# A change to a kernel

A Trainium2 kernel in raw Bass. Each change is traced through the code before it is run; then its result is given, and at the end why.

## The inputs

From the reference program:

~~~python
D_MODEL = 1024
BATCH = 1
SEQ = 256
DEPTH = 1
SSD_INNER = 2 * D_MODEL
SSD_HEAD_DIM = 64
SSD_HEADS = SSD_INNER // SSD_HEAD_DIM
SSD_GROUPS = 8
SSD_HEADS_PER_GROUP = SSD_HEADS // SSD_GROUPS
SSD_STATE = 128
SSD_CONV = 4
SSD_CHUNK = 128
SSD_CONV_DIM = SSD_INNER + 2 * SSD_GROUPS * SSD_STATE
SC_WIDTH = D_MODEL
SC_KERNEL = 3
N_EXPERTS = 64
TOP_K = 8
N_EXPERT_GROUPS = 8
TOPK_EXPERT_GROUPS = 4
D_EXPERT = 256
ROUTED_SCALE = 2.5
MOE_BLOCK = 128
LN_EPS = 1e-5
RMS_EPS = 1e-5
ALPHA = (2.0 * DEPTH) ** 0.25
BETA = (8.0 * DEPTH) ** -0.25
_IN_SIZES = (SSD_INNER, SSD_CONV_DIM, SSD_HEADS, SC_WIDTH, SC_WIDTH, SC_WIDTH, D_MODEL, D_MODEL)
IN_COLS = int(sum(_IN_SIZES))
IN_SPLITS = [int(v) for v in np.cumsum(_IN_SIZES)[:-1]]
DEPTH_2 = 2
HEAD_DIM = 64
FOX_HEADS = 8
FOX_WIDTH = FOX_HEADS * HEAD_DIM
POOL_GROUPS = 4
POOL_WINDOWS = (2, 4, 8, 16)
POOL_WIDTH = D_MODEL - FOX_WIDTH
POOL_GROUP_DIM = POOL_WIDTH // POOL_GROUPS
Q_BLOCK = 128
DECAY_LORA = 64
def setup_inputs(seed=0):
    out = dict(first_inputs(seed))
    for name, value in second_inputs(seed + 1).items():
        if name != "x":
            out[name + "_2"] = value
    return out
def setup_inputs(seed=0):
    import zlib
    import numpy as np
    out = dict(_drawn_inputs(seed))
    spreads = {}
    factors = {'ssd_conv_b': 8.0,
     'ssd_D': 7.569,
     'ssd_norm_w': 2.861,
     'hy_q_gain_2': 4.024,
     'hy_k_gain_2': 4.089,
     'rw_k_k_2': 6.462,
     'rw_ln_b_2': 6.932}
    for name, (base, spread) in spreads.items():
        noise = np.random.default_rng([zlib.crc32(name.encode()), seed]).standard_normal(out[name].shape)
        drawn = base * np.exp(spread * noise) if base else spread * noise
        out[name] = __import__('jax').numpy.asarray(drawn.astype(out[name].dtype))
    for name, factor in factors.items():
        out[name] = (out[name] * factor).astype(out[name].dtype)
    return out
~~~

## The kernel

This version passes the check below. Parts that the changes do not touch are left out, as marked.

~~~python
from contextlib import ExitStack
import concourse.bass as bass
from concourse import mybir
F32 = mybir.dt.float32
F32R = mybir.dt.float32r
I32 = mybir.dt.int32
ALU = mybir.AluOpType
ACT = mybir.ActivationFunctionType
AX_X = mybir.AxisListType.X
P = 128
T = 256
NT = T // P
D = 1024
KC = D // P
INNER = 2 * D
HEADS = 32
GROUPS = 8
HPG = HEADS // GROUPS
HD = 64
STATE = 128
XBC = INNER + 2 * GROUPS * STATE
EXPERTS = 64
# ... lines 23 to 37 left out
TW = 2048
BANKS = 8
R_BUFS = (3, 14)
TILE_STAGES = [("ada1", 8), ("z", 8), ("xbc", 16), ("sc", 12), ("gates", 8), ("sc_out", 4), ("gate1a", 2), ("gate1b", 2),
               ("ssd_out", 8),
               ("w_o", 4), ("ada2", 8), ("gate2a", 2), ("moe", 3), ("gate2b", 2), ("hy_in", 10), ("hy_out", 4),
               ("ffn0", 3 * (D_FF // F_E)), ("rw_r", 4), ("rw_k", 4), ("rw_v", 4), ("rw_o", 4),
               ("ffn1", 3 * (D_FF // F_E))]
# ... lines 46 to 55 stand in the diff
        out[name] = at
        at += n
    out["end"] = at
# ... lines 59 to 64 left out
UNITS = starts(UNIT_STAGES)
# ... lines 66 to 74 left out
GROUP = 32
# ... lines 76 to 179 left out
def rk(kind, q, i=0):
    return RK[kind, q, i]
ROUTE = starts([("iota", P), ("row", 16), ("part", 1), ("base", EXPERTS)])
ROWS = P * STEPS
OVER_COL = STEPS - FIRST_STEP["mixed"]
# ... lines 185 to 192 left out
def build(nc, a, out, dbg=None):
    with ExitStack() as ctx:
# ... lines 195 to 198 left out
        arena = ctx.enter_context(nc.sbuf_tensor("arena", [P, 16 * TW], F32))
        arena_r = nc.alloc_sbuf_tensor_at("arena_r", [P, (R_BUFS[1] - R_BUFS[0]) * TW], F32R,
                                          offset=arena_at + R_BUFS[0] * TW * 4)
        last_r = nc.alloc_sbuf_tensor_at("last_r", [P, 2, TW], F32R, offset=arena_at + 14 * TW * 4)
        twin_at = (nc.sbuf_base + 31) // 32 * 32
        twin = ctx.enter_context(nc.sbuf_tensor("twin", [P, TW], F32))
        twin_r = nc.alloc_sbuf_tensor_at("twin_r", [P, TW], F32R, offset=twin_at)
        spare_at = (nc.sbuf_base + 31) // 32 * 32
        spare = ctx.enter_context(nc.sbuf_tensor("spare", [P, 2, TW], F32))
        high = nc.alloc_sbuf_tensor_at("high", [P, 2, TW], F32R, offset=spare_at)
        cst = ctx.enter_context(nc.sbuf_tensor("cst", [P, N_CONST], F32))
        small = ctx.enter_context(nc.sbuf_tensor("small", [P, 556], F32))
        ps = ctx.enter_context(nc.psum_tensor("ps", [P, BANKS, 512], F32))
        sems = {}
        def sem(name):
            if name not in sems:
                sems[name] = ctx.enter_context(nc.semaphore(name))
            return sems[name]
        def buf(i, n=1):
            return arena[:, i * TW:(i + n) * TW]
        def rbuf(i, n=1):
            return arena_r[:, (i - R_BUFS[0]) * TW:(i - R_BUFS[0] + n) * TW]
# ... lines 221 to 234 left out
        def sml(name, n, off=0):
            at = small_at[name] + off
            return small[:, at:at + n]
        gates = sml("G", 2 * (EXPERTS + 1))
        ident, le, gt, ones = const("ident"), const("le"), const("gt"), const("ones")
        def bank(stage, i):
            if stage == "moe":
                return BANKS - MOE_BANKS + i % MOE_BANKS
            return (UNITS[stage] + i) % BANKS
        def use(stage, i):
            if stage == "moe":
                return units_in_bank(UNITS["moe"], bank(stage, i)) + i // MOE_BANKS
            moe = len(MOE) // MOE_BANKS if UNITS[stage] >= UNITS["moe"] and bank(stage, i) >= BANKS - MOE_BANKS else 0
# ... lines 248 to 253 stand in the diff
        def filled(mm, stage, i):
            mm.then_inc(sem(f"ps_full{bank(stage, i)}"), 1)
        def full(eng, stage, i):
            eng.wait_ge(sem(f"ps_full{bank(stage, i)}"), use(stage, i) + 1)
        def parts_of(stage, u):
            return gate2_parts if stage == "gate2b" else ada_parts[:, u % 2, :]
        def read(ins, stage, i):
            ins.then_inc(sem(f"ps_read{bank(stage, i)}"), 1)
        def was_read(eng, stage, i):
            eng.wait_ge(sem(f"ps_read{bank(stage, i)}"), use(stage, i) + 1)
# ... lines 264 to 272 left out
        def loaded(pe, stage, i, rounds=0):
            pe.wait_ge(sem(f"w_loaded{slot(stage, i)}"), ((TILES[stage] + i) // SLOTS + 1 + rounds) * 16)
        def used(mm, stage, i):
            mm.then_inc(sem(f"w_used{slot(stage, i)}"), 1)
        def splits(stage, i, rounds=0):
# ... lines 278 to 284 left out
        class Steps:
            def __init__(self, eng, order):
                self.eng, self.order, self.counts = eng, order, {}
            def __call__(self, ins, name=None):
                name = name or self.order
                self.counts[name] = self.counts.get(name, 0) + 1
                ins.then_inc(sem(name), 1)
                self.eng.wait_ge(sem(name), self.counts[name])
            def read(self, ins, stage, i):
                ins.then_inc(sem(f"ps_read{bank(stage, i)}"), 1)
                self.eng.wait_ge(sem(f"ps_read{bank(stage, i)}"), use(stage, i) + 1)
# ... lines 296 to 302 left out
        h_tok = tok(buf(3))
# ... lines 304 to 317 left out
        b14, b15 = buf(14), buf(15)
# ... lines 319 to 339 left out
        rt_scores, biased, picked, gsel, part_no, unit = (pairs_of(b14[:, 128 * i:128 * (i + 1)]) for i in range(6))
# ... lines 341 to 390 left out
        hidT_hi, hidT_lo = (rbuf(5)[:, o:o + 512].rearrange("p (t n) -> p t n", t=NT) for o in (1024, 1536))
        hT_hi, hT_lo = feat(rbuf(4)), feat(rbuf(13))
        y_hi, y_lo = feat(rbuf(9, 2)), feat(rbuf(7, 2))
        scv_hi, scv_lo = feat(rbuf(5)), feat(rbuf(11))
# ... lines 395 to 401 stand in the diff
        v_tok, og = tok(buf(6)[:, 0:D]), tok(buf(6)[:, D:2 * D])
        u_tok = tok(buf(7)[:, 0:D])
# ... lines 404 to 427 left out
        u_rw, yv = tok(buf(7)), tok(b14)
# ... lines 429 to 438 left out
        def p2(name, n, off=0):
            return sml("p2", n, P2[name] + off)
# ... lines 441 to 445 left out
        def _(sp):
# ... lines 447 to 453 left out
            def expert_rows(dst, src, s, landed):
                u = weights_of(s)
                first = sp.value_load(w_at[0:1, u:u + 1], min_val=0, max_val=2 * EXPERTS * P - P)
                sp.dma_start(dst, src[bass.ds(first & (EXPERTS * P - P), P), :],
                             cond=first < EXPERTS * P).then_inc(sem(f"{landed}{s % SETS}"), 16)
            def gate_up(s):
                expert_rows(gu_w[s % SETS], a["moe_gu"], s, "gu_in")
# ... lines 461 to 505 left out
            if dbg:
                for i, (name, ap) in enumerate(dbg):
                    src = {"arena": arena[:], "small": small[:]}[name]
                    sp.dma_start(ap, src).then_inc(sem("dbg"), 16)
                    sp.wait_ge(sem("dbg"), 16 * (i + 1))
        @block.gpsimd
        def _(pool):
# ... lines 513 to 520 left out
            pool.dma_start(b15[:, 616:1128], a["router_w"]).then_inc(sem("params1_in"), 16)
            row(rows1, a["rows1"]).then_inc(sem("params1_in"), 16)
            pool.dma_start(sml("p2", 100), a["p2_params"]).then_inc(sem("params1_in"), 16)
            pool.dma_start(route, a["route"]).then_inc(sem("params1_in"), 16)
            def rest_of_tiles(stage, n, first=0):
                for i in range(first, n):
                    s = slot(stage, i)
                    pool.wait_ge(sem(f"w_hi{s}"), splits(stage, i))
                    pool.tensor_tensor(ring_lo[:, s, :], ring[:, s, :], hi_of(stage, i).bitcast(F32),
                                       ALU.subtract).then_inc(sem(f"w_split{s}"), 1)
# ... lines 531 to 588 left out
            pool.dma_start(b15[:, 768:1024], a["f_w"]).then_inc(sem("hy_params_in"), 16)
            row(b15[:, 64:200], a["rows2"]).then_inc(sem("hy_params_in"), 16)
            pool.dma_start(b15[:, 256:768], a["pool_w"]).then_inc(sem("hy_params_in"), 16)
            pool.dma_start(b14, a["bands"]).then_inc(sem("hy_params_in"), 16)
            all_read(pool, "hy_out", 4)
            pool.dma_start(buf(0, 2)[:, 0:KC * 288], a["lora1"]).then_inc(sem("lora_in"), 16)
            pool.dma_start(buf(1)[:, 512:512 + D], a["lora2"]).then_inc(sem("lora_in"), 16)
            pool.dma_start(b14[:, D:2 * D], a["g2"][0:P, :]).then_inc(sem("lora_in"), 16)
            pool.dma_start(b15[0:32, D:2 * D], a["g2"][P:160, :]).then_inc(sem("lora_in"), 16)
            row(b15[:, 0:D], a["rw_kk_ka"][:, 0:D]).then_inc(sem("kk_in"), 16)
# ... lines 599 to 618 left out
            all_read(pool, "g2", 4)
            pool_step(pool.tensor_tensor(heads(buf(11)), heads(buf(10)), spread(sml("dec", 32), HD), ALU.mult))
            pool_step(pool.tensor_tensor(heads(buf(11)), heads(buf(11)), spread(v_mean, HD), ALU.add))
# ... lines 622 to 629 stand in the diff
            def carry(mm):
                if late:
                    mm.then_inc(sem(late.pop(0)), 1)
                return mm
# ... lines 634 to 636 left out
            def busy_in(stage, unit, count):
                claim(pe, stage, unit)
                busy(pb(stage, unit), count)
            def used_late(stage, i):
                late.append(f"w_used{slot(stage, i)}")
            def split(stage, i, rounds=0):
                pe.wait_ge(sem(f"w_split{slot(stage, i)}"), splits(stage, i, rounds))
            def three(dst, lhs, stage, tile, cols, start, stop):
                hi, lo = lhs
                w, rest = hi_of(stage, tile)[:, cols], ring_lo[:, slot(stage, tile), cols]
                head = pe.matmul(dst, hi, w, start=start, stop=False, skip_group_check=True)
                pe.matmul(dst, hi, rest, start=False, stop=False, skip_group_check=True)
                return head, pe.matmul(dst, lo, w, start=False, stop=stop, skip_group_check=True)
            def product_tok(stage, lhs, unit, tile, ready=None, quarter_ready=None, by_quarter=None):
                for t in range(NT):
                    claim(pe, stage, unit + t)
                for half in range(2):
                    if ready:
                        ready(half)
                    if half or not by_quarter:
                        split(stage, tile + half)
                    for t in range(NT):
                        for k in range(4 * half, 4 * half + 4):
                            if by_quarter and t == half == 0:
                                by_quarter(k)
                            if quarter_ready and t == k % 2 == 0:
                                quarter_ready(k // 2)
                            head, mm = three(pb(stage, unit + t), [part[:, k, tokens(t)] for part in lhs], stage,
                                             tile + half, slice((k % 4) * 512, (k % 4 + 1) * 512),
                                             k == 0, k == KC - 1)
                            if k == 4 * half and t == 0:
                                carry(head)
                        if half:
                            filled(mm, stage, unit + t)
# ... lines 671 to 676 stand in the diff
                hi, lo = parts
                count = hi.shape[1]
                for k in range(count):
                    if ready:
                        ready(k)
                    w, rest = hi_of(stage, tile)[:, cols(k)], ring_lo[:, slot(stage, tile), cols(k)]
                    head = pe.matmul(dst, w, hi[:, k, :], start=(k == 0), stop=False)
# ... lines 684 to 717 left out
            def turn(stage, unit, blocks):
                claim(pe, stage, unit)
                for n, src in enumerate(blocks):
                    mm = pe.transpose(pb(stage, unit)[0:src.shape[1], n * P:n * P + src.shape[0]], src, ident)
                    if n == 0 and len(blocks) > 1:
                        carry(mm)
                filled(mm, stage, unit)
# ... lines 725 to 727 left out
            def turn_tile(stage, t, src=h_tok):
                for i in range(4):
                    if t == 0:
                        claim(pe, stage, i)
                    for c in range(2):
                        mm = pe.transpose(pb(stage, i)[:, (2 * c + t) * P:(2 * c + t + 1) * P],
                                          src[:, t, (2 * i + c) * P:(2 * i + c + 1) * P], ident)
                        if t == c == 0:
# ... lines 736 to 741 stand in the diff
            def tokens(t):
                return slice(t * P, (t + 1) * P)
            def experts(stage):
                before, count = EXPERTS_BEFORE[stage], EXPERTS_OF[stage]
# ... lines 746 to 754 stand in the diff
                        head, mm = three(ps[:, 5 - t, :], (hT_hi[:, k, tokens(t)], hT_lo[:, k, tokens(t)]),
                                         stage, tile, slice((k % 4) * 512, (k % 4 + 1) * 512), k == 0, k == KC - 1)
                        if k == 0:
                            carry(head)
                        if t == NT - 1 and k == 3:
                            used(mm, stage, tile)
                    mm.then_inc(sem(f"gu_full{t}"), 1)
                    if t == NT - 1:
                        used_late(stage, tile)
# ... lines 764 to 772 left out
                def down(e, tile, rounds, t, first, last):
# ... lines 774 to 776 left out
                    for f in range(2):
                        for half in range(2):
                            fs = slice(f * P, (f + 1) * P)
                            head, mm = three(ps[:, 2 * t + half, :], (hidT_hi[:, t, fs], hidT_lo[:, t, fs]), stage, tile,
                                             slice(f * D + half * 512, f * D + half * 512 + 512),
                                             first and f == 0, last and f == 1)
                            if f == 0 and half == 0:
                                carry(head)
                    mm.then_inc(sem(f"down_done{t}"), 1)
                    if t == NT - 1:
# ... lines 787 to 808 stand in the diff
                    banks_read((2, 3, 6, 7))
                    busy(ps[:, 3, :], 1)
# ... lines 811 to 830 left out
            def shared_half(t, half):
                if t == 0:
                    split("moe", half)
                for k in range(4 * half, 4 * half + 4):
                    head, mm = three(ps[:, 5 - t, :], (hT_hi[:, k, tokens(t)], hT_lo[:, k, tokens(t)]), "moe", half,
# ... lines 836 to 881 left out
            def routed():
# ... lines 883 to 894 left out
                def gate_up(i):
                    claim(pe, "moe", mu("gu", i))
                    for s in units_of(i):
                        pe.wait_ge(sem(f"gu_in{s % SETS}"), 16 * (s // SETS + 1))
                    for k in range(KC):
                        if k % 4 == 0:
                            was_read(pe, "moe", mu("x", i, k // 4))
                        for h, (s, at) in enumerate(groups_of(i)):
                            mm = pe.matmul(pb("moe", mu("gu", i))[at, :], x_cols[:, k, at],
                                           gu_w[s % SETS][:, k * 512:(k + 1) * 512], start=(k == 0),
                                           stop=(k == KC - 1), skip_group_check=True)
                            if k == h == 0:
                                carry(mm)
                    filled(mm, "moe", mu("gu", i))
# ... lines 909 to 1010 left out
            def four_chunks(stage):
                def ready(half):
                    was_read(pe, stage, 2 * half)
                    was_read(pe, stage, 2 * half + 1)
                return ready
# ... lines 1016 to 1105 left out
            stack("router", router_w, EXPERTS, (h2_whole,),
                  ready=lambda k: was_read(pe, "h2T", k // 2))
            busy_in("router", 1, 2)
            stack_sums("router", const("sum2", EXPERTS), EXPERTS)
            pe.wait_ge(sem("h_lo"), KC + 4)
# ... lines 1111 to 1131 left out
            stack("f", b15[:, 768:1024].rearrange("p (k m) -> p k m", m=HEADS), HEADS, (hT_hi, hT_lo),
                  ready=lambda k: pe.wait_ge(sem("a0_lo"), k + 1))
            for u in range(5):
# ... lines 1135 to 1137 left out
                if u == 3:
                    pe.wait_ge(sem("qk_ready"), 1)
                    for i in range(4):
                        src = (q_tok, k_tok)[i // 2]
# ... lines 1142 to 1188 left out
            turn_all("attT", att_tok, 4)
            busy_in("hy_out", 0, 2)
            def half_of_catT(half):
                if half:
# ... lines 1193 to 1206 stand in the diff
            pe.wait_ge(sem("scaled"), 7)
            turn_tile("r0T", 0)
            busy_in("rw_r", 0, 1)
            pe.wait_ge(sem("r0_ready"), 1)
            turn_tile("r0T", 1)
# ... lines 1212 to 1217 left out
            for u in range(2):
                product_tok("rw_k", wide_parts("rw_k"), 2 * u, 2 * u,
                            ready=lambda half: pe.wait_ge(sem("variant_lo"), half + 5))
# ... lines 1221 to 1246 left out
            for u in range(2):
                product_tok("rw_v", wide_parts("rw_v"), 2 * u, 2 * u,
                            ready=lambda half: pe.wait_ge(sem("variant_lo"), half + 7))
# ... lines 1250 to 1419 left out
            for q in (2, 3):
                solved(q)
# ... lines 1422 to 1442 stand in the diff
            act.dma_start(cst[:], a["consts"]).then_inc(sem("const_in"), 16)
            step = Steps(act, "act_order")
# ... lines 1445 to 1450 left out
            def scaled_feat(stage, dst, gain, first, end):
                for i in range(first, end):
                    full(act, stage, i)
                    for c in range(2):
                        ins = fn(dst[:, 2 * i + c, :], pb(stage, i)[:, c * T:(c + 1) * T], ACT.Copy,
                                 scale=gain[:, 2 * i + c:2 * i + c + 1])
                        step(ins) if c == 0 else step.read(ins, stage, i)
# ... lines 1458 to 1464 stand in the diff
                for i in ((0, 1, 2) if u < 0 else (2 * u + 3, 2 * u + 4)):
                    if i < n:
                        round_tile(stage, i)
            def round_tiles(stage, *tiles):
                for i in tiles:
                    round_tile(stage, i)
            def hT_parts(stage, gain=None):
                for i in range(4):
                    full(act, stage, i)
                    if gain is None:
                        fn(rbuf(4)[:, i * 512:(i + 1) * 512], pb(stage, i), ACT.Copy).then_inc(sem("hT_hi"), 1)
                    else:
# ... lines 1477 to 1482 stand in the diff
            def root(n, off=0):
                roots[0] += 1
                act.wait_ge(sem("root_asked"), roots[0])
                step(fn(sml("rs", n, off), sml("sq", n, off), ACT.Sqrt), "root_done")
            scales = [0]
            def centred_rows(t):
                scales[0] += 1
                act.wait_ge(sem("scale_ready"), scales[0])
                fn(x[:, t, :], x[:, t, :], ACT.Identity, bias=sml("ms", 1, t),
                   scale=sml("rs", 1, t)).then_inc(sem("scaled"), 1)
            def scaled_rows(shifted=False):
                scales[0] += 1
                act.wait_ge(sem("scale_ready"), scales[0])
                if shifted:
                    ins = fn(h_tok[:, 0, :], x[:, 0, :], ACT.Identity, bias=sml("ms", 1), scale=sml("rs", 1))
                else:
                    ins = fn(h_tok[:, 0, :], x[:, 0, :], ACT.Copy, scale=sml("rs", 1))
                ins.then_inc(sem("scaled"), 1)
# ... lines 1501 to 1508 left out
            def warm(func):
                step(fn(sml("warm", 1), sml("one", 1), func))
            def experts(stage):
# ... lines 1512 to 1515 left out
                def hidden(e, t, warm=True):
# ... lines 1517 to 1519 left out
                    fn(hidT_hi[:, t, :], ps[:, 6 + t, 0:T], ACT.Copy).then_inc(sem(f"hidT_hi{t}"), 1)
# ... lines 1521 to 1549 left out
            def routed():
# ... lines 1551 to 1556 left out
                def y_rounded(i):
                    if i >= 2:
                        act.wait_ge(sem("combined"), i - 1)
                    for n in range(2):
                        full(act, "moe", mu("y", i, n))
                        fn(y_high[:, i % 2, n * 512:(n + 1) * 512], pb("moe", mu("y", i, n)),
                           ACT.Copy).then_inc(sem("y_high"), 1)
# ... lines 1564 to 1568 left out
                    fn(sg_s[:, i % 2, :], pb("moe", mu("gu", i))[:, 0:F_E], ACT.Silu).then_inc(sem("sg_s"), 1)
# ... lines 1570 to 1590 left out
            def h1_rounded(half):
                for c in range(4 * half, 4 * half + 4):
# ... lines 1593 to 1596 left out
                    fn(hT_hi[:, c, :], h1_whole[:, c, :], ACT.Copy).then_inc(sem("hT_hi"), 1)
# ... lines 1598 to 1691 left out
            for i in range(8):
                full(act, "yT", i)
                for c in range(2):
                    fn(y_hi[:, 2 * i + c, :], pb("yT", i)[:, c * T:(c + 1) * T], ACT.Copy,
                       scale=sp_param("norm_w", 16)[:, 2 * i + c:2 * i + c + 1]).then_inc(sem("y_hi"), 1)
            for j in (1, 2):
                round_tile("ssd_out", j, turn=True)
            for j in range(8):
                act.wait_ge(sem("merged"), j + 1)
                fn(hT_hi[:, j, :], ga[:, j, :], ACT.Copy).then_inc(sem("hi_w_o"), 1)
# ... lines 1702 to 1718 left out
            round_tile("moe", 0)
# ... lines 1720 to 1722 left out
            for i in range(4):
                was_read(act, "h2T", i)
                fn(rbuf(4)[:, i * 512:(i + 1) * 512], buf(10)[:, i * 512:(i + 1) * 512],
                   ACT.Copy).then_inc(sem("hT_hi"), 1)
# ... lines 1727 to 1732 left out
            round_tile("moe", 1)
            modulated(act, "ada2", 1)
            act.dma_start(h2_rows.rearrange("(t p) n -> p t n", p=P), h_tok).then_inc(sem("h2_stored"), 16)
            round_tile("moe", 2)
# ... lines 1737 to 1743 left out
            for c in range(KC):
# ... lines 1745 to 1748 left out
                fn(hT_hi[:, c, :], a0_whole[:, c, :], ACT.Copy).then_inc(sem("hT_hi"), 1)
# ... lines 1750 to 1755 left out
            for i in range(10):
# ... lines 1757 to 1768 left out
                    round_tile("hy_out", 0)
                    act.wait_ge(sem(f"w_used{slot('hy_in', 8)}"), (TILES["hy_in"] + 8) // SLOTS + 1)
                    round_tile("hy_out", 1)
                act.wait_ge(sem("hy_scale"), i % 2 + 1)
                full(act, "hy_in", i)
                step.read(fn(hy[i // 2][:, i % 2, :], pb("hy_in", i), ACT.Sigmoid if i // 2 == 3 else ACT.Copy,
                             scale=sml("hs", 1, i % 2)), "hy_in", i)
# ... lines 1776 to 1801 left out
            fn(rbuf(4)[:, 0:D], buf(13)[:, 0:D], ACT.Copy).then_inc(sem("hi_catT"), 1)
            for i in range(2):
                full(act, "attT", i)
                fn(rbuf(4)[:, D + i * 512:D + (i + 1) * 512], pb("attT", i), ACT.Copy).then_inc(sem("hi_catT"), 1)
            round_tiles("hy_out", 2, 3)
# ... lines 1807 to 1814 stand in the diff
            root(1, 1)
            round_tile("rw_r", 2)
            def round_quarter(q):
                act.wait_ge(sem("variant"), q + 1)
                at = slice(q * 512, (q + 1) * 512)
                fn(rbuf(11)[:, at], buf(6)[:, at], ACT.Copy).then_inc(sem("variant_hi"), 1)
# ... lines 1821 to 1825 left out
            def round_halves(stage, src, first):
                for half in range(2):
                    act.wait_ge(sem("variant"), first + half)
                    at = slice(half * D, (half + 1) * D)
                    fn(wide_hi[stage][:, at], src[:, at], ACT.Copy).then_inc(sem("variant_hi"), 1)
# ... lines 1831 to 1912 left out
                solved(q)
            level(2, 1)
# ... lines 1915 to 1921 stand in the diff
            for q in (2, 3):
                level(q, 4)
            root(16)
            for q in (2, 3):
# ... lines 1926 to 1941 stand in the diff
            step = Steps(dve, "dve_order")
            ts, tt, stt = dve.tensor_scalar, dve.tensor_tensor, dve.scalar_tensor_tensor
            M, A, S = ALU.mult, ALU.add, ALU.subtract
# ... lines 1945 to 1951 left out
            def half_moments(src, t, half):
                step(dve.bn_stats(sml("st", 6, 12 * t + 6 * half), src[:, t, half * 512:(half + 1) * 512]))
                if half:
                    step(dve.bn_aggr(sml("mv", 2, 2 * t), sml("st", 12, 12 * t)))
# ... lines 1956 to 1969 left out
            def ask_rms(t):
                step(stt(out=sml("ms", 1, t), in0=mv[:, t, 0:1], scalar=mv[:, t, 0:1], in1=mv[:, t, 1:2], op0=M, op1=A))
                step(ts(sml("sq", 1, t), sml("ms", 1, t), RMS_EPS_2, None, A), "root_asked")
# ... lines 1973 to 1976 left out
            def rms_of_first():
                roots[0] += 1
                dve.wait_ge(sem("root_done"), roots[0])
                step(dve.reciprocal(sml("rs", 1), sml("rs", 1)), "scale_ready")
            def rms_of_second(name):
                ask_rms(1)
                inverse_root(1, 1)
                step(ts(h_tok[:, 1, :], x[:, 1, :], sml("rs", 1, 1), None, M), name)
# ... lines 1985 to 2013 left out
            def rest_of_tile(stage, i, rounds=0):
                s = slot(stage, i)
                dve.wait_ge(sem(f"w_hi{s}"), splits(stage, i, rounds))
                tt(ring_lo[:, s, :], ring[:, s, :], hi_of(stage, i).bitcast(F32), S).then_inc(sem(f"w_split{s}"), 1)
            def rest_ahead(stage, u, n):
                for i in ((0, 1, 2) if u < 0 else (2 * u + 3, 2 * u + 4)):
                    if i < n:
                        rest_of_tile(stage, i)
            def rest_of_tiles(stage, *tiles):
                for i in tiles:
                    rest_of_tile(stage, i)
            hT_hi_seen = [0]
            def hT_parts(stage, gain=None, lo=13):
                for i in range(4):
                    chunks = 1 if gain is None else 2
                    hT_hi_seen[0] += chunks
                    dve.wait_ge(sem("hT_hi"), hT_hi_seen[0])
                    for c in range(chunks):
                        if gain is None:
                            at = slice(i * 512, (i + 1) * 512)
                            step.read(tt(rbuf(lo)[:, at], pb(stage, i), rbuf(4)[:, at].bitcast(F32), S), stage, i)
                        else:
                            j = 2 * i + c
# ... lines 2037 to 2042 stand in the diff
                step(tt(tmp, tmp, dst, A))
                step(tt(dst, dst, e, M))
                step(dve.reciprocal(tmp, tmp))
# ... lines 2046 to 2085 left out
                rest_of_tile("moe", 2)
# ... lines 2087 to 2099 left out
            def experts(stage):
# ... lines 2101 to 2105 left out
                def hidden(e, t):
                    dve.wait_ge(sem(f"hidT_hi{t}"), before + e + 1)
                    tt(hidT_lo[:, t, :], ps[:, 6 + t, 0:T], hidT_hi[:, t, :].bitcast(F32), S).then_inc(sem(f"hidT{t}"), 1)
# ... lines 2109 to 2138 left out
            step(dve.tensor_copy(c_cols, spread(sml("sq", 8), 32)), "c_cols")
# ... lines 2140 to 2147 left out
            def h1_sums(half):
                for c in range(4 * half, 4 * half + 4):
# ... lines 2150 to 2155 left out
                    else:
                        ins.then_inc(sem("h1_whole"), 1)
            def h1_rest(half):
                for c in range(4 * half, 4 * half + 4):
                    hT_hi_seen[0] += 1
                    dve.wait_ge(sem("hT_hi"), hT_hi_seen[0])
                    tt(h1_lo[:, c, :], h1_whole[:, c, :], hT_hi[:, c, :].bitcast(F32), S).then_inc(sem("h_lo"), 1)
# ... lines 2163 to 2311 left out
                dve.wait_ge(sem("hT_hi"), hT_hi_seen[0])
                was_read(dve, "h2T", i)
                tt(rbuf(13)[:, at], buf(10)[:, at], rbuf(4)[:, at].bitcast(F32), S).then_inc(sem("h_lo"), 1)
            rest_of_tile("moe", 0)
# ... lines 2316 to 2347 left out
            rest_of_tile("moe", 1)
# ... lines 2349 to 2395 left out
                read(dve.tensor_copy(x_cols[:, 4:8, :], pb("moe", mu("x", i, 1)).rearrange(
                    "p (k n) -> p k n", n=P)), "moe", mu("x", i, 1))
# ... lines 2398 to 2447 left out
            def a0_sum(i):
                full(dve, "a0T", i)
                for c in range(2 * i, 2 * i + 2):
# ... lines 2451 to 2454 left out
                    else:
                        ins.then_inc(sem("a0_whole"), 1)
            def a0_rest(i):
                for c in range(2 * i, 2 * i + 2):
                    hT_hi_seen[0] += 1
                    dve.wait_ge(sem("hT_hi"), hT_hi_seen[0])
                    tt(hT_lo[:, c, :], a0_whole[:, c, :], hT_hi[:, c, :].bitcast(F32), S).then_inc(sem("a0_lo"), 1)
# ... lines 2462 to 2491 left out
            step(dve.tensor_reduce(sml("sq", 32), heads(buf(12)), AX_X, A))
# ... lines 2493 to 2506 left out
            rest_of_tiles("hy_out", 0, 1)
            def row_max(h):
# ... lines 2509 to 2511 left out
                src = pb("att", 3 * h)[:, 0:3 * P].rearrange("p (b n) -> p b n", n=P)
# ... lines 2513 to 2516 left out
            def attend(h):
# ... lines 2518 to 2520 left out
                for t in range(NT):
                    ins = stt(out=att_tok[:, t, cols], in0=pb("att", 3 * h + 2)[:, t * HD:(t + 1) * HD],
# ... lines 2523 to 2533 left out
            step(tt(rbuf(13)[:, 0:D], buf(13)[:, 0:D], rbuf(4)[:, 0:D].bitcast(F32), S), "lo_catT")
            for i in range(2):
                at = slice(D + i * 512, D + (i + 1) * 512)
                dve.wait_ge(sem("hi_catT"), i + 2)
# ... lines 2538 to 2554 stand in the diff
                    cols, t = slice(i % 2 * 512, i % 2 * 512 + 512), i // 2
                    if i % 2 == 0:
# ... lines 2557 to 2584 left out
            def rest_of_halves(stage, src, first):
                for half in range(2):
                    dve.wait_ge(sem("variant_hi"), first + half)
# ... lines 2588 to 2613 left out
            step(dve.tensor_reduce(sml("sq", 32), heads(buf(12)), AX_X, A))
# ... lines 2615 to 2657 left out
                full(dve, "kT", i)
                step.read(dve.tensor_copy(buf(12)[:, i * 512:(i + 1) * 512], pb("kT", i)), "kT", i)
            eye = const("eye", CH)
# ... lines 2661 to 2669 stand in the diff
                y = yv[:, t, at]
                step(tt(heads(y), heads(y), spread(sml("rs", count, 16 * t + first), HD), M))
                step(tt(y, y, g_tok[:, t, at], M))
                step(tt(y, y, tok(buf(11))[:, t, at], A), name)
# ... lines 2674 to 2742 left out
            level(3, 4)
            tile_spread(0)
            level(2, 5)
# ... lines 2746 to 2776 stand in the diff
    same = j // CH == s // CH
    f = np.float32
# ... lines 2779 to 2803 left out
    at = [0]
# ... lines 2805 to 2864 left out
        for unit, col in {"solo": ((0, 0),), "mixed": ((0, 0), (1, 2 * GROUP)), "narrow": ((0, 0), (1, GROUP))}[ORDER[i]]:
# ... lines 2866 to 2920 left out
~~~

## The check

Each version is built for the chip and then run in the instruction-level simulator with its race detector on. The run must end, and the outputs must be finite and agree with the reference within bounds. A version can fail by a data race, a semaphore race, a deadlock, NaN or inf, wrong values, a read of memory that it has not written, or a refusal by the build. The simulator fills memory that was never written with NaN and refuses most reads of bytes that still belong to an earlier tile.

## Change 1, to the kernel above

~~~diff
--- before.py
+++ after.py
@@ -46,10 +46,10 @@
 UNIT_STAGES = [("ada1", 8), ("h1T", 4), ("z", 8), ("dt", 3), ("xbc", 32), ("sc", 24), ("dec", 2), ("gates", 16), ("xsT", 8),
                ("BT", 2), ("ssd", 64), ("gate1a", 2), ("sc_out", 8), ("gate1b", 2), ("yT", 8), ("ssd_out", 8), ("w_o", 4),
                ("ada2", 8), ("gate2a", 2), ("h2T", 4), ("router", 3), ("gate2b", 2), ("moe", 0), ("a0T", 4), ("f", 3), ("hy_in", 10), ("qkT", 4),
-               ("att", 24), ("pool", 4), ("mix", 4), ("attT", 2), ("hy_out", 4), ("f0T", 4), ("r0T", 4),
+               ("att", 24), ("pool", 4), ("mix", 4), ("attT", 2), ("hy_out", 4), ("f0T", 8), ("r0T", 4),
                ("rw_r", 4), ("rw_k", 4), ("lw", 1), ("la", 1), ("w2", 4), ("a2", 4), ("lg", 2), ("L", 4), ("PC", 1),
                ("rw_v", 4), ("g2", 4), ("artT", 8), ("bT", 4), ("kT", 4), ("rk", 117),
-               ("yoT", 4), ("rw_o", 4), ("f1T", 4)]
+               ("yoT", 4), ("rw_o", 4), ("f1T", 8)]
 def starts(stages):
     at, out = 0, {}
     for name, n in stages:
@@ -248,6 +248,8 @@
             return (UNITS[stage] + i) // BANKS + moe
         def pb(stage, i):
             return ps[:, bank(stage, i), :]
+        def pair_unit(stage, t, n):
+            return ((1, 2, 3, 0) if t else (5, 4, 6, 7))[n] - UNITS[stage] & BANKS - 1
         def claim(pe, stage, i):
             if use(stage, i):
                 pe.wait_ge(sem(f"ps_read{bank(stage, i)}"), use(stage, i))
@@ -395,7 +397,12 @@
         h1_lo = feat(rbuf(3))
         w_hi = [rbuf(i) for i in (9, 10, 11, 12, 7, 8)]
         high3 = [high[:, 0, :], high[:, 1, :], twin_r[:, :]]
+        own_hi = {"hy_out": [high[:, 1, :], twin_r[:, :], high[:, 0, :], rbuf(7)],
+                  "rw_o": [twin_r[:, :], last_r[:, 1, :], high[:, 1, :], rbuf(6)]}
+        yo0_hi, yo0_lo = (rbuf(12)[:, o:o + D].rearrange("p (c t) -> p c t", t=P) for o in (0, D))
         def hi_of(stage, i):
+            if stage in own_hi:
+                return own_hi[stage][i]
             return w_hi[slot(stage, i)] if stage in ("ffn0", "ffn1") else high3[(TILES[stage] + i) % 3]
         a0_whole = feat(buf(10))
         q_tok, k_tok = tok(buf(5)[:, 0:D]), tok(buf(5)[:, D:2 * D])
@@ -622,8 +629,7 @@
             pool_step(pool.tensor_tensor(tok(buf(11)), tok(buf(11)), rows(buf(12)[:, D:2 * D], NT), ALU.add))
             pool_step(pool.tensor_tensor(tok(buf(11)), tok(buf(11)), g_tok, ALU.mult))
             pool_step(pool.tensor_tensor(g_tok, g_tok, rows(buf(12)[:, 0:D], NT), ALU.mult), "y_parts")
-            rest_of_tiles("rw_o", 1)
-            rest_of_tiles("rw_o", 3, 2)
+            rest_of_tiles("rw_o", 4)
         @block.tensor
         def _(pe):
             late = []
@@ -671,6 +677,23 @@
                     if not half:
                         used(mm, stage, tile)
                 used_late(stage, tile + 1)
+            def half_of_unit(stage, lhs, t, u, half, ready=None):
+                if half == 0:
+                    claim(pe, stage, 2 * u + t)
+                if ready:
+                    ready(half)
+                split(stage, 2 * u + half)
+                for k in range(4 * half, 4 * half + 4):
+                    head, mm = three(pb(stage, 2 * u + t), lhs(t, k), stage, 2 * u + half,
+                                     slice((k % 4) * 512, (k % 4 + 1) * 512), k == 0, k == KC - 1)
+                    if k == 4 * half:
+                        carry(head)
+                if half:
+                    filled(mm, stage, 2 * u + t)
+                    if t:
+                        used_late(stage, 2 * u + half)
+                elif t:
+                    used(mm, stage, 2 * u)
             def feat_sum(stage, unit, tile, parts, cols, ready=None):
                 claim(pe, stage, unit)
                 dst = pb(stage, unit)[:, 0:T]
@@ -736,6 +759,11 @@
                             carry(mm)
                     if t == 1:
                         filled(mm, stage, i)
+            def turn_rows_of(stage, t, src, i):
+                turn(stage, 2 * (1 - t) + i, [src[:, t, (4 * i + c) * P:(4 * i + c + 1) * P] for c in range(4)])
+            def turn_pairs(stage, t):
+                for n in range(4):
+                    turn(stage, pair_unit(stage, t, n), [h_tok[:, t, c * P:(c + 1) * P] for c in (2 * n, 2 * n + 1)])
             def turn_half(stage, half):
                 for i in range(2 * half, 2 * half + 2):
                     turn(stage, i, [h_tok[:, t, (2 * i + c) * P:(2 * i + c + 1) * P] for c in range(2) for t in range(NT)])
@@ -746,9 +774,14 @@
                 def gate_up(e, j, rounds, t, warm, turned=None):
                     if warm:
                         pe.wait_ge(sem(f"hid{t}"), before + e)
+                    if turned:
+                        banks_read((5 - t,))
                     for k in range(KC):
+                        if turned and t == 0 and k == 6:
+                            pe.wait_ge(sem(SECOND[stage]), 1)
+                            turn_pairs(turned, 1)
                         if turned and k % 2 == 0:
-                            was_read(pe, turned, k // 2)
+                            was_read(pe, turned, pair_unit(turned, t, k // 2))
                         tile = gate_up_tile(j, k // 4)
                         if t == 0 and k % 4 == 0:
                             split(stage, tile, rounds)
@@ -787,22 +820,24 @@
                         used_late(stage, tile)
                 def step(e, j, rounds=0, first=False, second=False):
                     warm = not first or before > 0
-                    gate_up(e, j, rounds, 0, warm, turned=first and TURNED[stage])
+                    turned = TURNED[stage] if first else None
+                    gate_up(e, j, rounds, 0, warm, turned)
                     if not first:
                         turn_hidden(e - 1, 1, warm)
                         down(e - 1, down_tile(j - 1), rounds, 0, second, False)
-                    gate_up(e, j, rounds, 1, warm)
+                    gate_up(e, j, rounds, 1, warm, turned)
+                    if first:
+                        banks_read((0, 1, 2, 3, 6, 7))
                     turn_hidden(e, 0, warm)
                     if not first:
                         down(e - 1, down_tile(j - 1), rounds, 1, second, False)
                 TURNED = {"ffn0": "f0T", "ffn1": "f1T"}
+                SECOND = {"ffn0": "f0_ready", "ffn1": "f1_ready"}
                 def banks_read(banks=range(BANKS)):
                     units = UNITS[TURNED.get(stage, "moe")]
                     for b in banks:
                         moe = len(MOE) // MOE_BANKS if stage != "moe" and b >= BANKS - MOE_BANKS else 0
                         pe.wait_ge(sem(f"ps_read{b}"), units_in_bank(units, b) + moe)
-                if stage != "moe":
-                    banks_read()
                 if stage == "moe":
                     pe.wait_ge(sem("marks"), 4)
                     sum_bases()
@@ -1193,14 +1228,13 @@
                     all_read(pe, "attT", 2)
                 else:
                     pe.wait_ge(sem("lo_catT"), 1)
-            for u in range(2):
-                product_tok("hy_out", (hT_hi, hT_lo), 2 * u, 2 * u, ready=half_of_catT)
-            busy_in("f0T", 0, 2)
+            def cat_of(t, k):
+                return hT_hi[:, k, tokens(t)], hT_lo[:, k, tokens(t)]
+            for t, u, half in ((0, 0, 0), (1, 0, 0), (0, 0, 1), (0, 1, 0), (0, 1, 1), (1, 0, 1), (1, 1, 0)):
+                half_of_unit("hy_out", cat_of, t, u, half, half_of_catT)
             pe.wait_ge(sem("scaled"), 6)
-            turn_tile("f0T", 0)
-            busy_in("r0T", 0, 1)
-            pe.wait_ge(sem("f0_ready"), 1)
-            turn_tile("f0T", 1)
+            turn_pairs("f0T", 0)
+            half_of_unit("hy_out", cat_of, 1, 1, 1)
             experts("ffn0")
             busy(ps[:, 5, :], 3)
             pe.wait_ge(sem("acc_read"), 4)
@@ -1422,21 +1456,26 @@
             for q in (2, 3):
                 chunk_maps(q)
             chain(2)
+            pe.wait_ge(sem("rw_y"), 1)
+            for i in range(2):
+                turn_rows_of("yoT", 0, yv, i)
             carried_out(1)
-            busy_in("yoT", 0, 7)
-            for i in range(4):
-                if i == 2:
-                    busy_in("rw_o", 0, 1)
-                if i % 2 == 0:
-                    pe.wait_ge(sem("rw_y"), i // 2 + 1)
-                turn("yoT", i, [yv[:, t, (2 * i + c) * P:(2 * i + c + 1) * P] for c in range(2) for t in range(NT)])
-            for u in range(2):
-                product_tok("rw_o", (hT_hi, hT_lo), 2 * u, 2 * u, ready=four_chunks("yoT"))
-            busy_in("f1T", 0, 2)
+            def yo_of(t, k):
+                return (hT_hi[:, k, tokens(1)], hT_lo[:, k, tokens(1)]) if t else (yo0_hi[:, k, :], yo0_lo[:, k, :])
+            def yo_ready(t):
+                return lambda half: was_read(pe, "yoT", 2 * (1 - t) + half)
+            for u, half in ((0, 0), (0, 1), (1, 0)):
+                half_of_unit("rw_o", yo_of, 0, u, half, yo_ready(0))
+            for i in range(2):
+                pe.wait_ge(sem("rw_y"), i + 2)
+                turn_rows_of("yoT", 1, yv, i)
+            half_of_unit("rw_o", yo_of, 0, 1, 1)
+            for half in range(2):
+                half_of_unit("rw_o", yo_of, 1, 0, half, yo_ready(1))
             pe.wait_ge(sem("scaled"), 8)
-            turn_tile("f1T", 0)
-            pe.wait_ge(sem("f1_ready"), 1)
-            turn_tile("f1T", 1)
+            turn_pairs("f1T", 0)
+            for half in range(2):
+                half_of_unit("rw_o", yo_of, 1, 1, half)
             experts("ffn1")
         @block.scalar
         def _(act):
@@ -1458,7 +1497,7 @@
             def round_tile(stage, i, rounds=0, turn=False):
                 loaded(act, stage, i, rounds)
                 s = slot(stage, i)
-                if turn or (stage not in ("ffn0", "ffn1", "moe") and i >= 3):
+                if turn or (stage not in ("ffn0", "ffn1", "moe", "hy_out", "rw_o") and i >= 3):
                     act.wait_ge(sem(f"w_used{slot(stage, i - 3)}"), (TILES[stage] + i - 3) // SLOTS + 1)
                 fn(hi_of(stage, i), ring[:, s, :], ACT.Copy).then_inc(sem(f"w_hi{s}"), 1)
             def round_ahead(stage, u, n):
@@ -1477,6 +1516,18 @@
                         for c in range(2):
                             fn(hT_hi[:, 2 * i + c, :], pb(stage, i)[:, c * T:(c + 1) * T], ACT.Copy,
                                scale=gain[:, 2 * i + c:2 * i + c + 1]).then_inc(sem("hT_hi"), 1)
+            def gained_hi(stage, t, gain):
+                for c in range(KC):
+                    unit = pair_unit(stage, t, c // 2)
+                    full(act, stage, unit)
+                    fn(hT_hi[:, c, t * P:(t + 1) * P], pb(stage, unit)[:, c % 2 * P:(c % 2 + 1) * P], ACT.Copy,
+                       scale=gain[:, c:c + 1]).then_inc(sem("hT_hi"), 1)
+            def yo_hi(t):
+                for i in range(2):
+                    unit = 2 * (1 - t) + i
+                    full(act, "yoT", unit)
+                    dst = hT_hi[:, 4 * i:4 * i + 4, P:T] if t else yo0_hi[:, 4 * i:4 * i + 4, :]
+                    fn(dst, pb("yoT", unit).rearrange("p (c t) -> p c t", t=P), ACT.Copy).then_inc(sem("hT_hi"), 1)
             def stacked_sums(stage):
                 full(act, stage, 0)
                 step.read(fn(stacked, pb(stage, 0)[:, 0:T], ACT.Copy), stage, 0)
@@ -1807,8 +1858,9 @@
             round_tiles("ffn0", 0, 1)
             root(1, 0)
             scaled_rows()
+            gained_hi("f0T", 0, p2("ffn_norm", 8))
             root(1, 1)
-            hT_parts("f0T", p2("ffn_norm", 8))
+            gained_hi("f0T", 1, p2("ffn_norm", 8))
             experts("ffn0")
             root(1, 0)
             scaled_rows()
@@ -1915,7 +1967,7 @@
             level(3, 1)
             level(2, 2)
             full(act, "rk", rk("yq", 1))
-            round_tile("rw_o", 0)
+            round_tiles("rw_o", 0, 1)
             level(3, 2)
             level(2, 3)
             level(3, 3)
@@ -1926,16 +1978,17 @@
                 solved(q)
             full(act, "rk", rk("yq", 2))
             round_tile("rw_o", 2)
+            full(act, "rk", rk("yq", 3))
+            round_tile("rw_o", 3)
+            yo_hi(0)
             root(16, 16)
-            hT_parts("yoT")
-            act.wait_ge(sem("rw_y"), 2)
-            round_tile("rw_o", 1)
-            round_ahead("rw_o", 0, 4)
+            yo_hi(1)
             round_tiles("ffn1", 0, 1)
             root(1, 0)
             scaled_rows()
+            gained_hi("f1T", 0, p2("ffn_norm", 8, 8))
             root(1, 1)
-            hT_parts("f1T", p2("ffn_norm", 8, 8))
+            gained_hi("f1T", 1, p2("ffn_norm", 8, 8))
             experts("ffn1")
         @block.vector
         def _(dve):
@@ -2037,6 +2090,25 @@
                             ins = stt(out=hT_lo[:, j, :], in0=pb(stage, i)[:, c * T:(c + 1) * T],
                                       scalar=gain[:, j:j + 1], in1=hT_hi[:, j, :].bitcast(F32), op0=M, op1=S)
                             step(ins) if c == 0 else step.read(ins, stage, i)
+            def gained_lo(stage, t, gain):
+                for c in range(KC):
+                    if c % 2 == 0:
+                        hT_hi_seen[0] += 2
+                        dve.wait_ge(sem("hT_hi"), hT_hi_seen[0])
+                    unit = pair_unit(stage, t, c // 2)
+                    at = slice(t * P, (t + 1) * P)
+                    ins = stt(out=hT_lo[:, c, at], in0=pb(stage, unit)[:, c % 2 * P:(c % 2 + 1) * P],
+                              scalar=gain[:, c:c + 1], in1=hT_hi[:, c, at].bitcast(F32), op0=M, op1=S)
+                    if c % 2:
+                        read(ins, stage, unit)
+            def yo_lo(t):
+                for i in range(2):
+                    unit = 2 * (1 - t) + i
+                    hT_hi_seen[0] += 1
+                    dve.wait_ge(sem("hT_hi"), hT_hi_seen[0])
+                    cs = slice(4 * i, 4 * i + 4)
+                    lo, hi = (hT_lo[:, cs, P:T], hT_hi[:, cs, P:T]) if t else (yo0_lo[:, cs, :], yo0_hi[:, cs, :])
+                    read(tt(lo, pb("yoT", unit).rearrange("p (c t) -> p c t", t=P), hi.bitcast(F32), S), "yoT", unit)
             def log1p_exp(e, ln, tmp, dst):
                 step(ts(tmp, e, 1.0, -1.0, A, A))
                 step(ts(dst, tmp, 0.0, None, ALU.is_equal))
@@ -2538,17 +2610,22 @@
                 step.read(tt(rbuf(13)[:, at], pb("attT", i), rbuf(4)[:, at].bitcast(F32), S), "attT", i)
             rest_of_tiles("hy_out", 2, 3)
             rest_of_tiles("ffn0", 0, 1)
-            for i in range(4):
-                cols, t = slice(i // 2 * 512, i // 2 * 512 + 512), i % 2
-                full(dve, "hy_out", i)
-                step.read(tt(x[:, t, cols], pb("hy_out", i), x[:, t, cols], A), "hy_out", i)
-                if i == 3:
-                    rms_of_first()
-                half_moments(x, t, i // 2)
-                if i == 2:
-                    ask_rms(0)
-            rms_of_second("f0_ready")
-            hT_parts("f0T", p2("ffn_norm", 8))
+            def added_half(stage, t, u):
+                cols, i = slice(u * 512, u * 512 + 512), 2 * u + t
+                full(dve, stage, i)
+                step.read(tt(x[:, t, cols], pb(stage, i), x[:, t, cols], A), stage, i)
+                half_moments(x, t, u)
+            def added_rows(stage, turned, gain, name):
+                added_half(stage, 0, 0)
+                added_half(stage, 0, 1)
+                ask_rms(0)
+                rms_of_first()
+                added_half(stage, 1, 0)
+                gained_lo(turned, 0, gain)
+                added_half(stage, 1, 1)
+                rms_of_second(name)
+                gained_lo(turned, 1, gain)
+            added_rows("hy_out", "f0T", p2("ffn_norm", 8), "f0_ready")
             def ffn(stage):
                 experts(stage)
                 for i in range(4):
@@ -2661,9 +2738,9 @@
             def tile_heads(ap, t):
                 return heads(tok(ap)[:, t, :])
             def tile_squares(t):
-                step(tt(tile_heads(b15, t), tile_heads(b14, t), tile_heads(b14, t), M))
+                step(tt(tile_heads(buf(0), t), tile_heads(b14, t), tile_heads(b14, t), M))
             def tile_spread(t):
-                step(dve.tensor_reduce(sml("sq", 16, 16 * t), tile_heads(b15, t), AX_X, A))
+                step(dve.tensor_reduce(sml("sq", 16, 16 * t), tile_heads(buf(0), t), AX_X, A))
                 step(ts(sml("sq", 16, 16 * t), sml("sq", 16, 16 * t), 1.0 / HD, GN_EPS, M, A), "root_asked")
             def tile_out(t, first, count, name=None):
                 at = slice(first * HD, (first + count) * HD)
@@ -2746,31 +2823,20 @@
             level(3, 5)
             inverse_root(16)
             dve.wait_ge(sem("y_parts"), 1)
-            tile_out(0, 0, 16)
+            tile_out(0, 0, 16, "rw_y")
             for q in (2, 3):
                 chunk_maps(q)
             chain(2)
+            yo_lo(0)
             carried_out(1)
             tile_squares(1)
             tile_spread(1)
             inverse_root(16, 16)
             for first in (0, 8):
                 tile_out(1, first, 8, "rw_y")
-            hT_parts("yoT")
-            rest_of_tile("rw_o", 1)
-            rest_ahead("rw_o", 0, 4)
+            yo_lo(1)
             rest_of_tiles("ffn1", 0, 1)
-            for i in range(4):
-                cols, t = slice(i // 2 * 512, i // 2 * 512 + 512), i % 2
-                full(dve, "rw_o", i)
-                step.read(tt(x[:, t, cols], pb("rw_o", i), x[:, t, cols], A), "rw_o", i)
-                if i == 3:
-                    rms_of_first()
-                half_moments(x, t, i // 2)
-                if i == 2:
-                    ask_rms(0)
-            rms_of_second("f1_ready")
-            hT_parts("f1T", p2("ffn_norm", 8, 8))
+            added_rows("rw_o", "f1T", p2("ffn_norm", 8, 8), "f1_ready")
             ffn("ffn1")
 def _consts(np):
     j, s = np.arange(P)[:, None], np.arange(P)[None, :]
~~~

### Trace

1. Inventory, in diff order.
- `f0T` and `f1T` grow from 4 to 8 units; every later unit start moves.
- `pair_unit` maps (t, n) to banks 5,4,6,7 for t=0 and 1,2,3,0 for t=1.
- `own_hi` gives hy_out and rw_o own high parts; `yo0_hi/lo` lie in `rbuf(12)`.
- Pool splits all four rw_o tiles.
- PE: `half_of_unit`, `turn_rows_of`, `turn_pairs`; `gate_up` turns the second token tile at k=6; `banks_read` is split; hy_out and rw_o are reordered.
- ACT: `gained_hi`, `yo_hi`, the w_used exemption, rounding moved.
- DVE: `gained_lo`, `yo_lo`, `added_rows`; the squares scratch moves from b15 to buf(0).

2. Unit starts. Summing the table gives hy_out 277, f0T 281, r0T 289, rw_r 293, rk 342, yoT 459, rw_o 463, f1T 467. hy_out banks are 5,6,7,0. `(…)[n] - UNITS[stage] & BANKS - 1` parses as (bank − start) & 7: 5−281=−276, &7 is 4, and unit 285 has bank 5. Eight units cover eight banks once, for f1T as well. Each is read once by `gained_lo`, so later `use` counts agree.

3. Does f0T's first turn claim a bank whose reader waits for PE? PE issues (t,u,half) = 000, 100, 001, 010, 011, 101, 110, then waits `scaled` 6. Units 0, 2 and 1 (banks 5, 7, 6) are filled by then; unit 3 (bank 0) is half summed. `turn_pairs("f0T",0)` claims 5,4,6,7. DVE reads units 0 and 2, asks the root, then `added_half(stage,1,0)` reads unit 1 before `gained_lo`. The claims can be met. Bank 0 is not touched until PE's last `half_of_unit`.

4. Does `gained_hi` overwrite cat data still needed? Tile 0 writes `hT_hi[:, c, 0:128]` after the transposes are full; all t=0 cat matmuls precede those in PE order, and PE finishes matmuls in program order. The remaining (1,1,1) reads columns 128:256. Tile 1's write follows a turn issued after it. The columns keep them apart.

5. First `gate_up`. At t=0, `banks_read((5,))` and `was_read` of bank 5 precede its k=0 write; k=2, 4 wait banks 4 and 6. At k=6 PE waits `f0_ready`, then turns tile 1 into 1,2,3,0. `f0_ready` needs unit 3 (already filled), `gained_lo(0)`, whose four banks were turned, and ACT's second root, which follows `gained_hi(0)`. None waits for k=6, so no cycle. The turns use other banks than the open sum in bank 5. At t=1 the target is bank 4, read at t=0's k=2. `banks_read((0,1,2,3,6,7))` counts only units before f0T, but `was_read` has waited for all eight f0T banks by then.

6. PSUM collisions. In `gained_lo`, `hT_hi_seen[0] += 2` at even c waits for both ACT reads of a bank before DVE starts there. `yo_lo` waits for its single ACT read. Counts agree: 8 increments per `gained_hi`, 4×2 waited; 2 per `yo_hi`, 2×1 waited.

7. The even-c `stt` in `gained_lo` carries no increment; only odd c does `read`. Can PE see ps_read before even c's write? The Trainium skill's PSUM page calls the VectorE queue strict FIFO, and its semaphore increments fire on instruction completion. The two writes are disjoint columns with no dependency between them, and the later instruction of the same engine signals. The skill's stale-read measurements concern a next DVE op reading the earlier output, which does not occur here. Strict FIFO supports the order, though it leaves some risk.

8. hy_out high parts. TILES["hy_out"]=97, so tiles 0 to 2 keep high3[1], twin, high3[0]. Tile 3 changes to `rbuf(7)`, so the exemption from the w_used wait is justified. Taking six slots, tile 100 has slot 4, and `w_hi[4]` is also `rbuf(7)`. The next ffn0 tile there, 106, uses the same ring slot, freed by `used_late("hy_out",3)` after the last hy_out matmul. The earlier content of its first half, `u_tok`, feeds pool/mix, which precede attT; those matmul lines are left out.

9. w_used. hy_out: tile 0 is marked in (1,0,0), tile 1 late after (1,0,1) and carried by (1,1,0), tile 2 there, tile 3 late into `experts`. All are the last readers. rw_o: tiles 0 and 1 by t=1, the late one carried by `turn`, then 2 and 3. At most one is pending at a carry.

10. rw_o high parts: twin, buf(15), high 1, buf(6), four distinct places. DVE's squares of buf(15) moved to buf(0), which frees it for ACT's early `round_tiles("rw_o", 0, 1)`. Other late readers of buf(0), buf(6) and buf(15) are left out. The rounding of tile 3 waits for `yq` 3, that of tile 2 for `yq` 2. Pool waits for the w_hi of tiles 0 to 3 in ACT's order, and w_split keeps one increment per tile.

11. yoT. t=0 uses units 2,3 (461,462: banks 5,6) before `carried_out(1)`. Its claims need rk units 453 and 454 read. If those belonged to `carried_out(1)`, PE would block; the last four rk units, 455 to 458, lie in banks 7,0,1,2, but the RK numbering is left out. Tile 1 takes banks 3,4.

12. DVE `yo_lo(0)` waits for `yo_hi(0)`, which stands after `full(act,"rk",rk("yq",3))`, and DVE enters `carried_out(1)` afterwards. A cycle arises if PE needs DVE's part of that call to fill yq 3 or yoT units 2 and 3. The body is left out; no printed line shows such a need.

13. `rw_y`: `tile_out(0,…,"rw_y")` makes 1, and the halves of tile 1 make 2 and 3. PE waits 1, then i+2 = 2, 3. Each half covers 8 heads = 512 columns, exactly four 128-blocks of `turn_rows_of`.

14. yo0 in buf(12): kT lived there, but ACT writes after yq 3 is full, past those matmuls in PE order as far as printed; Pool's later reads of buf(12) end with `y_parts`, which DVE waits for before its `rw_y` 1, and PE's yoT turns wait for that. Could ffn1's first rounds overwrite it? TILES["ffn1"] = 117 + 3·(D_FF/F_E): with an odd quotient slots 0,1 give rbuf(9),(10); with an even one slot 3 gives rbuf(12), and ACT could write while PE reads (0,1,1). D_FF is left out, so this stays a risk. In the odd case ffn1 tile 3 reuses slot 3 only after rw_o tile 1 is used by t=1.

15. rw_o t=1 reads hT columns 128:256, while f1T tile 0 writes 0:128 before (1,1) runs: disjoint. f1T t=0 claims banks 5,6 (yoT t0), 4 (yoT unit 1) and 7 (rw_o unit 0), all read by then. t=1 claims 1,2,3,0, read before `f1_ready`.

16. After ffn0, r0T moves to banks 1 to 4. Banks 1 to 3 held accumulators, which `acc_read` 4 covers; bank 4's gate sums are read before the last hidden turn. `scaled` 7 comes later still.

17. Weighing: the printed ordering closes. Residual risks are the left-out D_FF parity, the `carried_out` order and scratch lifetimes, with a race or a deadlock the likely failure. The riskiest new access is ACT's tile-0 write to hT while hy_out's last half reads it, closed by its columns `t * P:(t + 1) * P`. The forecast is a pass.

Verdict before the run: it passes the check (chance of passing: 69 in 100).

### Result

The version passed the check. It also gave the right result on a Trainium2 chip.

## Why change 1 passed

A near version failed with a data race:

~~~text
RaceCondition: Single-core race (core 0)
WRITE(arena) without proper synchronization with prior op READ(last_r_51) which is Pool instruction #155, but this WRITE is only synchronized with Pool instructions through #148.
Prior Instruction I-5919 :  PL TensorTensor wait:S[w_hi3]>=21 out=[dt.float32r@ring_lo_49_set+6144:[[12288, 128], [1, 2048]]] in=[dt.float32@ring_set+6144:[[12288, 128], [1, 2048]], dt.float32@last_r_51_set+2048:[[4096, 128], [1, 2048]]] op=AluOpType.subtract  update:S[w_split3]++1
[cut]
~~~

From that version to this one:

~~~diff
--- before.py
+++ after.py
@@ -2739,7 +2739,7 @@
                 return heads(tok(ap)[:, t, :])
             def tile_squares(t):
-                step(tt(tile_heads(b15, t), tile_heads(b14, t), tile_heads(b14, t), M))
+                step(tt(tile_heads(buf(0), t), tile_heads(b14, t), tile_heads(b14, t), M))
             def tile_spread(t):
-                step(dve.tensor_reduce(sml("sq", 16, 16 * t), tile_heads(b15, t), AX_X, A))
+                step(dve.tensor_reduce(sml("sq", 16, 16 * t), tile_heads(buf(0), t), AX_X, A))
                 step(ts(sml("sq", 16, 16 * t), sml("sq", 16, 16 * t), 1.0 / HD, GN_EPS, M, A), "root_asked")
             def tile_out(t, first, count, name=None):
~~~

The easiest place to break was `buf(15)`. The new `own_hi` puts the high part of rw_o tile 1 in `last_r[:, 1, :]`, which lies over `buf(15)`, and ACT now fills it early with `round_tiles("rw_o", 0, 1)`. Pool then subtracts it in `rest_of_tiles("rw_o", 4)`, after signalling `"y_parts"`. No printed DVE line waits for that subtract before `tile_squares(1)`. DVE therefore may not write `buf(15)` there, and `tile_heads(buf(0), t)` moves the scratch away.

The near version differs only in that scratch, which was `b15`. Its message names a Pool subtract into ring slot 3 (offset 6144 = 3·2048) that reads `last_r` at offset 2048, the `buf(15)` half. The write is to `arena` and is ordered only with Pool instructions through #148, while the reader is #155. The message does not name the writing instruction; by the diff it is one of the two `tile_squares` calls. #148 is seven before the reader, while the printed Pool code puts only the tile 0 subtract and a few waits between `y_parts` and it. That may point to `tile_squares(0)`, whose call is left out, ahead of the `y_parts` wait.

The deciding rule, from the code and the message, is that a write needs a wait covering the other engine's earlier read. In the kernel before the change the `b15` scratch was safe from this because rw_o tile 1 was rounded into `high3`, after `act.wait_ge(sem("rw_y"), 2)`. That no other late use of `buf(0)` conflicts rests on the run, since some of its users are left out.

The trace in hindsight. The forecast was right. Step 10 decided it: it lists the four places of the rw_o high parts and says the squares "moved to buf(0), which frees it". It did not name Pool's read, the access the near version raced with. 

Steps 8, 10, 11, 12 and 14 rested on left-out lines. The pass settles, for the simulator, their doubts over `carried_out` and scratch lifetimes. Step 14's parity is settled by the message: rw_o tile 1 is tile 114 + 3·(D_FF/F_E), and it sits in slot 3 of six, so the quotient is odd. The first two ffn1 tiles then take slots 0 and 1, `rbuf(9)` and `rbuf(10)`, not `rbuf(12)`.

To carry over. When a change parks a rounded tile in a buffer that also served as scratch, and fills it earlier, list every later writer of those bytes under each alias and find the wait that orders it after the other engines' reads, or see that the scratch has moved.
